# A change to a kernel

A Trainium2 kernel in Tile for eight cores. Each change is traced through the code before it is run; then its result is given, and at the end why.

## The inputs

From the reference program:

~~~python
D_MODEL = 2048
BATCH = 1
SEQ = 512
DEPTH = 1
CHUNK = 64
Q_BLOCK = 128
MIX_WIDTH = D_MODEL
HG_WIDTH = MIX_WIDTH // 2
SB_WIDTH = MIX_WIDTH - HG_WIDTH
HG_HEAD_DIM = 128
HG_HEADS = HG_WIDTH // HG_HEAD_DIM
SB_HEAD_DIM = 128
SB_HEADS = SB_WIDTH // SB_HEAD_DIM
D_FF = -(-(8 * D_MODEL) // (3 * 256)) * 256
IN_COLS = 4 * HG_WIDTH + 3 * SB_WIDTH
IN_SPLITS = (HG_WIDTH, 2 * HG_WIDTH, 3 * HG_WIDTH, 4 * HG_WIDTH,
             4 * HG_WIDTH + SB_WIDTH, 4 * HG_WIDTH + 2 * SB_WIDTH)
N_MOD = 6
EPS = 1e-6
TINY = 1e-30
kernel_name = "hymba_hgrn2_stickbreaking_adaln_trunk"
_drawn_inputs = setup_float32
def setup_float32(seed: int = 0) -> dict:
    key = jax.random.key(0)
    ks = jax.random.split(key, 16)
    f32 = jnp.float32
    def normal(k, shape, scale):
        return jax.random.normal(k, shape, f32) * scale
    def gain(k, shape):
        return 1.0 + 0.02 * jax.random.normal(k, shape, f32)
    return {
        'x': normal(ks[0], (BATCH, SEQ, D_MODEL), 1.0),
        'c': normal(ks[1], (BATCH, D_MODEL), 1.0),
        'norm1_g': gain(ks[2], (DEPTH, D_MODEL)),
        'w_in': normal(ks[3], (DEPTH, D_MODEL, IN_COLS), D_MODEL ** -0.5),
        'hg_lb_logits': normal(ks[4], (DEPTH, HG_WIDTH), 0.5),
        'hg_out_g': gain(ks[5], (DEPTH, HG_WIDTH)),
        'sb_q_g': gain(ks[6], (DEPTH, SB_HEAD_DIM)),
        'sb_k_g': gain(ks[7], (DEPTH, SB_HEAD_DIM)),
        'sb_out_g': gain(ks[8], (DEPTH, SB_WIDTH)),
        'w_out': normal(ks[9], (DEPTH, MIX_WIDTH, D_MODEL), MIX_WIDTH ** -0.5),
        'norm2_g': gain(ks[10], (DEPTH, D_MODEL)),
        'w_ffn_in': normal(ks[11], (DEPTH, D_MODEL, 2 * D_FF), D_MODEL ** -0.5),
        'w_ffn_out': normal(ks[12], (DEPTH, D_FF, D_MODEL), D_FF ** -0.5),
        'w_ada': normal(ks[13], (DEPTH, D_MODEL, N_MOD * D_MODEL), 0.5 * D_MODEL ** -0.5),
        'b_ada': normal(ks[14], (DEPTH, N_MOD * D_MODEL), 0.01),
    }
def setup_float32(seed=0):
    import zlib
    import numpy as np
    out = dict(_drawn_inputs(seed))
    spreads = {}
    factors = {'norm1_g': 8.0,
     'hg_out_g': 8.0,
     'sb_q_g': 8.0,
     'sb_k_g': 8.0,
     'sb_out_g': 8.0,
     'norm2_g': 8.0,
     'b_ada': 4.489}
    for name, (base, spread) in spreads.items():
        noise = np.random.default_rng([zlib.crc32(name.encode()), seed]).standard_normal(out[name].shape)
        drawn = base * np.exp(spread * noise) if base else spread * noise
        out[name] = jnp.asarray(drawn.astype(out[name].dtype))
    for name, factor in factors.items():
        out[name] = (out[name] * factor).astype(out[name].dtype)
    return out
def setup_inputs():
    return {k: jnp.asarray(v).astype(jnp.bfloat16) for k, v in setup_float32(0).items()}
~~~

## The kernel

This version passes the check below.

~~~python
import numpy as np
import ml_dtypes
import concourse.bass as bass
import concourse.tile as tile
from concourse import mybir
BF = mybir.dt.bfloat16
F32 = mybir.dt.float32
F16 = mybir.dt.float16
U16 = mybir.dt.uint16
AF = mybir.ActivationFunctionType
OP = mybir.AluOpType
D = 2048
T = 512
FF = 5632
FFC = FF // 8
EPS = 1e-6
LN_TINY = -69.07755278982137
LEVELS = (128, 64, 32, 16, 8, 4, 2, 1)
SMALL = (16, 8, 4, 2, 1, 0)
SYNC = mybir.DependencyInfo(mybir.DependencyClass.Sync, mybir.DependencyReason.DATA)
GROUP = [list(range(8))]
def input_shard_spec():
    return {}
def _constants():
    p = np.arange(128)[:, None]
    q = np.arange(128)[None, :]
    ident = (p == q).astype(np.float32)
    neg_tri = -(p >= q).astype(np.float32)
    neg_mask = np.where(p >= q, -30000.0, 0.0)
    strict = (p < q).astype(np.float32)
    s = np.arange(128)[:, None] % 32
    t = np.arange(32)[None, :]
    lm = []
    for h in SMALL:
        if h == 0:
            lm.append(s == t)
        else:
            lm.append((s // (2 * h) == t // (2 * h)) & (s % (2 * h) < h) & (t % (2 * h) >= h))
    lm = np.concatenate([m.astype(np.float32) for m in lm], axis=1)
    return np.concatenate([ident, neg_tri, neg_mask, strict, lm], axis=1).astype(ml_dtypes.bfloat16)
def kernel(tc, ins, outs):
    nc = tc.nc
    V, S, G, PE, SP = nc.vector, nc.scalar, nc.gpsimd, nc.tensor, nc.sync
    out = outs[0]
    pid = nc.partition_id()
    table = nc.inline_tensor(_constants(), name="ctab")
    from contextlib import ExitStack
    es = ExitStack()
    with es:
        es.enter_context(tc.manual_schedule(engines={mybir.EngineType.PE, mybir.EngineType.SP}))
        P0 = es.enter_context(tc.sbuf_pool(name="p0", bufs=1))
        PA_cm = tc.sbuf_pool(name="pa", bufs=1)
        pa = PA_cm.__enter__()
        PM_cm = tc.sbuf_pool(name="pm", bufs=1)
        PM = PM_cm.__enter__()
        PS = es.enter_context(tc.psum_pool(name="ps", bufs=1))
        BUFS = {"mm": 3, "mx": 4, "acc": 1}
        def ps(shape, dt, tag, name):
            return PS.tile(shape, dt, tag=tag, bufs=BUFS[tag], name=name)
        def after(load, inst):
            tc.add_manual_dep(load.ins, inst.ins.name, SYNC, reason="keep the DMA engines free for the exchange")
        consts = P0.tile([128, 4 * 128 + 192], BF, name="consts")
        ident_t = P0.tile([128, 128], BF, name="ident")
        ident = ident_t[:]
        G.memset(ident, 1.0)
        G.affine_select(ident, ident, pattern=[[-1, 128]], compare_op=OP.is_equal, fill=0.0, base=0, channel_multiplier=1)
        neg_tri = consts[:, 128:256]
        neg_mask = consts[:, 256:384]
        strict = consts[:, 384:512]
        lmask = consts[:, 512:704].rearrange("p (l t) -> p l t", l=6)
        ones = P0.tile([128, 128], BF, name="ones")
        neg1 = P0.tile([128, 128], F16, name="neg1")
        half = P0.tile([128, 384], F16, name="half")
        ident_h, neg_tri_h, neg_mask_h = half[:, 0:128], half[:, 128:256], half[:, 256:384]
        onecol = P0.tile([128, 1], F32, name="onecol")
        G.memset(onecol[:], 1.0)
        eps = P0.tile([128, 1], F32, name="eps")
        identf = P0.tile([128, 128], F32, name="identf")
        G.memset(eps[:], EPS)
        G.memset(ones[:], 1.0)
        G.memset(neg1[:], -1.0)
        wout = P0.tile([128, 16, 256], BF, name="wout")
        G.memset(wout[:, 0:2, :], 0.0)
        every_o = P0.tile([128, 2, 8, 512], BF, name="every_o")
        every_x = P0.tile([128, 2, 8, 512], BF, name="every_x")
        every_mod = P0.tile([128, 8, 4], F32, name="every_mod")
        every_sh2 = P0.tile([128, 8, 2], BF, name="every_sh2")
        st_all = P0.tile([8, 2, 2, 256], BF, name="st_all")
        vb = P0.tile([6, 256], BF, name="vb")
        n1rows = P0.tile([2, 128], BF, name="n1rows")
        vrows = P0.tile([6, 128], BF, name="vrows")
        VB = P0.tile([128, 14], F32, name="VB")
        VT = P0.tile([128, 6], F32, name="VT")
        modv = P0.tile([128, 12], F32, name="modv")
        A2 = P0.tile([128, 2], F32, name="A2")
        xoT = P0.tile([128, 2, T], BF, name="xoT")
        xo = P0.tile([128, 4, 256], BF, name="xo")
        g2bc = P0.tile([128, 256], F32, name="g2bc")
        csil = P0.tile([128, 16], BF, name="csil")
        crows = P0.tile([16, 128], BF, name="crows")
        SP.dma_start(out=crows[:], in_=ins["c"][0].rearrange("(a p) -> a p", p=128))
        S.dma_start(out=vb[:], in_=ins["b_ada"][0].rearrange("(j x) -> j x", j=6)[:, bass.ds(pid * 256, 256)])
        S.dma_start(out=n1rows[:], in_=ins["norm1_g"][0, bass.ds(pid * 256, 256)].rearrange("(a p) -> a p", p=128))
        S.preload_act_table_set("natural_log_exp_and_others")
        cc_cm = tc.collective(
            replica_groups=GROUP,
            shared_outs=[every_mod[:], every_sh2[:], every_o[:], every_x[:], st_all[:]],
            sems=12)
        cc = cc_cm.__enter__()
        MOD, SH2, ST0, OO, XX = 0, 1, 2, 4, 8
        def gather(coll, dst, src, sem, pattern="R p f -> S p R f"):
            coll.remote_dma_broadcast_einops(dst, src, remote_sem=coll.sems[sem], repeat=pattern)
            coll.wait_inc(coll.sems[sem], 16, acquire=[dst])
        xt = [pa.tile([128, D], BF, tag="xt", bufs=4, name=f"xt{tb}") for tb in range(4)]
        w1 = pa.tile([128, 16, 7, 128], BF, name="w1")
        hT = pa.tile([128, 16, T], BF, name="hT")
        w_src = ins["w_in"][0].rearrange("(k p) c -> p k c", p=128)
        order = [1, 0, 5, 4, 2, 6, 3]
        ada_src = ins["w_ada"][0].rearrange("(k p) c -> p k c", p=128)
        ada = {}
        def load_ada(j, pool=pa, tag="ada", bufs=3):
            ada[j] = pool.tile([128, 16, 256], BF, tag=tag, bufs=bufs, name=f"ada{j}")
            return SP.dma_start(out=ada[j][:], in_=ada_src[:, :, bass.ds(pid * 256 + j * D, 256)])
        def load_w(c):
            return SP.dma_start(out=w1[:, :, c, :], in_=w_src[:, :, bass.ds(pid * 128 + order[c] * 1024, 128)])
        for tb in range(4):
            SP.dma_start(out=xt[tb][:], in_=ins["x"][0, tb * 128:(tb + 1) * 128, :])
        load_ada(1)
        load_ada(0)
        load_w(0)
        PTs = []
        for H in range(2):
            t = PM.tile([128, 2, 128], BF, name=f"PT{H}")
            G.memset(t[:], 0.0)
            PTs.append(t)
        pvc = ps([128, 16], BF, "acc", "pvc")
        PE.transpose(pvc[:], crows[:], ident[0:16, 0:16])
        cT = P0.tile([128, 16], F32, name="cT")
        V.tensor_copy(cT[:], pvc[:])
        ce = P0.tile([128, 16], F32, name="ce")
        S.activation(ce[:], cT[:], AF.Exp, scale=-1.0)
        V.tensor_scalar(ce[:], ce[:], 1.0, None, OP.add)
        V.reciprocal(ce[:], ce[:])
        csilf = P0.tile([128, 16], F32, name="csilf")
        V.tensor_tensor(csil[:], ce[:], cT[:], OP.mult)
        G.tensor_copy(csilf[:], csil[:])
        V.tensor_copy(identf[:], ident)
        pv = ps([128, 14], BF, "acc", "pv")
        for i in range(2):
            PE.transpose(pv[:, 6 * i:6 * i + 6], vb[:, i * 128:(i + 1) * 128], ident[0:6, 0:6])
        PE.transpose(pv[:, 12:14], n1rows[:], ident[0:2, 0:2])
        V.tensor_copy(VB[:], pv[:])
        n1g = VB[:, 12:14]
        b_of = lambda j: VB[:, 0:12].rearrange("p (i j) -> p j i", j=6)[:, j, :]
        n2g, hg_g, sb_g, sbk_g = VT[:, 0:2], VT[:, 2:3], VT[:, 3:4], VT[:, 5:6]
        sbq_g = P0.tile([128, 1], F32, name="sbq_g")
        def mod_sum(j, acc, ks):
            for k in ks:
                if k == 0:
                    V.tensor_scalar(acc[:], ada[j][:, 0, :], csilf[:, 0:1], None, OP.mult)
                else:
                    V.scalar_tensor_tensor(acc[:], ada[j][:, k, :], csilf[:, k:k + 1], acc[:], OP.mult, OP.add)
        def mod_finish(j, acc):
            pm = ps([128, 2], F32, "mx", f"pm{j}")
            for i in range(2):
                PE.matmul(pm[:, i:i + 1], lhsT=acc[:, i * 128:(i + 1) * 128], rhs=onecol[:], start=True, stop=True)
            V.tensor_tensor(modv[:, 2 * j:2 * j + 2], pm[:], b_of(j), OP.add)
            return modv[:, 2 * j:2 * j + 2]
        def mod_steps(j, done=None, dst=None):
            pm = ps([128, 2], F32, "mx", f"pm{j}")
            for i in range(2):
                for k in range(16):
                    PE.matmul(pm[:, i:i + 1], lhsT=ada[j][:, k, i * 128:(i + 1) * 128], rhs=csil[:, k:k + 1],
                              start=k == 0, stop=k == 15)
                    yield
            dst = modv[:, 2 * j:2 * j + 2] if dst is None else dst
            gates["mod", j] = V.tensor_tensor(dst, pm[:], b_of(j), OP.add)
            if done:
                done(dst)
        def mod(j, dst=None):
            for _ in mod_steps(j, dst=dst):
                pass
            return modv[:, 2 * j:2 * j + 2] if dst is None else gates["mod", j]
        fillers = []
        def fill(n=2):
            for _ in range(n):
                if not fillers:
                    return
                try:
                    next(fillers[0])
                except StopIteration:
                    fillers.pop(0)
        def flush():
            while fillers:
                fill()
        junk = PM.tile([128, D], BF, name="junk")
        rs = {}
        gates = {}
        wrm = ps([128, 2, 256], F32, "acc", "wrm")
        def warm(n):
            for _ in range(n):
                PE.matmul(wrm[:], lhsT=ones[:], rhs=wout[:, 0:2, :], start=True, stop=True)
        def x_squares(tb):
            ss = PM.tile([128, 1], F32, tag="ss", bufs=4, name=f"ss{tb}")
            if tb % 2 == 0:
                S.activation(junk[:], xt[tb][:], AF.Square, accum_out=ss[:])
            else:
                xv = xt[tb][:].rearrange("p (a f) -> p a f", a=8)
                V.scalar_tensor_tensor(hT[:, 0:8, 256:512] if tb == 1 else hT[:, 8:16, 256:512], xv, 1.0, xv,
                                       OP.mult, OP.mult, accum_out=ss[:])
            rs[tb] = ss
        def x_rstd(tb):
            r = PM.tile([128, 1], F32, tag="rs", bufs=4, name=f"r{tb}")
            S.activation(r[:], rs[tb][:], AF.Ln, bias=eps[:], scale=1.0 / D)
            S.activation(r[:], r[:], AF.Exp, scale=-0.5)
            rs[tb] = r
        def x_scale(tb):
            V.tensor_scalar(xt[tb][:], xt[tb][:], rs[tb][:], None, OP.mult)
        def transposes(H, kg):
            pt = ps([128, 4, 256], BF, "mx", f"pt{H}{kg}")
            for kk in range(4):
                for tb in range(2):
                    PE.transpose(pt[:, kk, tb * 128:(tb + 1) * 128], xt[2 * H + tb][:, (kg * 4 + kk) * 128:(kg * 4 + kk + 1) * 128], ident)
            rs["pt", H, kg] = pt
        def evacuate(H, kg):
            dst = hT[:, kg * 4:kg * 4 + 4, H * 256:(H + 1) * 256]
            if kg % 2 == 0:
                S.activation(dst, rs["pt", H, kg][:], AF.Copy)
            else:
                V.tensor_copy(dst, rs["pt", H, kg][:])
        send_mod = P0.tile([128, 4], F32, name="send_mod")
        ET = mybir.EngineType
        with tc.manual_schedule(engines={ET.PE, ET.SP, ET.DVE, ET.Activation}):
            warm(12)
            x_squares(0)
            x_rstd(0)
            x_squares(1)
            x_scale(0)
            x_squares(2)
            x_rstd(1)
            x_scale(1)
            x_squares(3)
            x_rstd(2)
            x_scale(2)
            for kg in range(4):
                transposes(0, kg)
            evacuate(0, 0)
            x_rstd(3)
            evacuate(0, 1)
            x_scale(3)
            evacuate(0, 2)
            evacuate(0, 3)
            sc1 = mod(1)
            V.scalar_tensor_tensor(send_mod[:, 0:2], sc1, 1.0, n1g, OP.add, OP.mult)
            for kg in range(3):
                transposes(1, kg)
                evacuate(1, kg)
            sent = mod(0, send_mod[:, 2:4])
            transposes(1, 3)
            evacuate(1, 3)
        gather(cc, every_mod[:], send_mod[:], MOD)
        warm(3)
        after(load_w(1), sent)
        SP.dma_start(out=consts[:], in_=table[:, :])
        G.tensor_copy(half[:], consts[:, 0:384])
        for c in range(2, 4):
            load_w(c)
        SP.dma_start(out=vrows[0:2, :], in_=ins["norm2_g"][0, bass.ds(pid * 256, 256)].rearrange("(a p) -> a p", p=128))
        SP.dma_start(out=vrows[2:3, :], in_=ins["hg_out_g"][0:1, bass.ds(pid * 128, 128)])
        SP.dma_start(out=vrows[3:4, :], in_=ins["sb_out_g"][0:1, bass.ds(pid * 128, 128)])
        SP.dma_start(out=vrows[4:5, :], in_=ins["sb_q_g"][0:1, :])
        SP.dma_start(out=vrows[5:6, :], in_=ins["sb_k_g"][0:1, :])
        for c in range(4, 7):
            load_w(c)
        SP.dma_start(out=wout[:], in_=ins["w_out"][0].rearrange("(k p) c -> p k c", p=128)[:, :, bass.ds(pid * 256, 256)])
        SP.dma_start(out=xo[:], in_=ins["x"][0].rearrange("(a p) c -> p a c", p=128)[:, :, bass.ds(pid * 256, 256)])
        load_ada(2)
        load_ada(4)
        load_ada(3)
        for k in range(16):
            a1, s1 = every_mod[:, k // 2, (k % 2):(k % 2) + 1], every_mod[:, k // 2, 2 + (k % 2):3 + (k % 2)]
            if k % 3 == 1:
                S.activation(hT[:, k, :], hT[:, k, :], AF.Identity, bias=s1, scale=a1)
            else:
                V.tensor_scalar(hT[:, k, :], hT[:, k, :], a1, s1, OP.mult, OP.add)
        def proj(p, c, lo, hi, ks=range(16)):
            for k in ks:
                PE.matmul(p, lhsT=w1[:, k, c, :], rhs=hT[:, k, lo:hi], start=k == 0, stop=k == 15)
                fill()
        st = {}
        def silu(dst, p, n, nm):
            a = PM.tile([128, n], F32, tag=f"sa{n}", bufs=1 if n == 512 else 2, name=f"sa{nm}")
            V.tensor_scalar(a[:], p[:], -1.0, 40.0, OP.mult, OP.min)
            S.activation(a[:], a[:], AF.Exp)
            S.activation(a[:], a[:], AF.Ln, bias=1.0)
            S.activation(a[:], a[:], AF.Exp, scale=-1.0)
            V.tensor_tensor(dst, p[:], a[:], OP.mult)
        pf = ps([128, T], F32, "mm", "pf")
        proj(pf[:], 0, 0, T)
        a = PM.tile([128, T], F32, name="fa")
        S.activation(a[:], pf[:], AF.Abs)
        S.activation(a[:], a[:], AF.Exp, scale=-1.0)
        S.activation(a[:], a[:], AF.Ln, bias=1.0)
        mn = PM.tile([128, T], F32, name="mn")
        V.tensor_scalar(mn[:], pf[:], LN_TINY, 0.0, OP.max, OP.min)
        kx = PM.tile([128, T], F32, name="kx")
        V.tensor_scalar(kx[:], pf[:], -1.0, 0.0, OP.mult, OP.min)
        b = PM.tile([128, T], F32, name="b")
        for H in range(2):
            sl = slice(H * 256, (H + 1) * 256)
            V.tensor_tensor_scan(b[:, sl], mn[:, sl], a[:, sl], 0.0, OP.add, OP.subtract)
        G.tensor_tensor(kx[:], kx[:], a[:], OP.subtract)
        kk = PM.tile([128, T], BF, name="kk")
        S.activation(kk[:], kx[:], AF.Exp)
        pq = ps([128, T], F32, "mm", "pq")
        proj(pq[:], 1, 0, T)
        qa = PM.tile([128, T], BF, name="qa")
        silu(qa[:], pq, T, "q")
        KQ = {}
        for lg in range(2):
            E = PM.tile([128, 4, T], BF, name=f"E{lg}")
            for l2 in range(2):
                Dl = pa.tile([128, 2, T], F32, tag="xt", bufs=4, name=f"D{lg}{l2}")
                for ll in range(2):
                    h = LEVELS[lg * 4 + l2 * 2 + ll]
                    bv = b[:].rearrange("p (n two h) -> p n two h", two=2, h=h)
                    dv = Dl[:, ll, :].rearrange("p (n two h) -> p n two h", two=2, h=h)
                    anchor = bv[:, :, 0, h - 1:h].to_broadcast([128, 256 // h, h])
                    eng = G if ll else V
                    eng.tensor_tensor(dv[:, :, 0, :], anchor, bv[:, :, 0, :], OP.subtract)
                    eng.tensor_tensor(dv[:, :, 1, :], bv[:, :, 1, :], anchor, OP.subtract)
                S.activation(E[:, l2 * 2:l2 * 2 + 2, :], Dl[:], AF.Exp)
                for ll in range(2):
                    l = lg * 4 + l2 * 2 + ll
                    h = LEVELS[l]
                    ev = E[:, l2 * 2 + ll, :].rearrange("p (n two h) -> p n two h", two=2, h=h)
                    for two, m in ((0, kk), (1, qa)):
                        mv = m[:].rearrange("p (n two h) -> p n two h", two=2, h=h)
                        V.tensor_tensor(ev[:, :, two, :], ev[:, :, two, :], mv[:, :, two, :], OP.mult)
                    KQ[l] = E[:, l2 * 2 + ll, :]
        e = PM.tile([128, 256], BF, name="eA")
        S.activation(e[:], b[:, 0:256], AF.Exp, bias=b[:, 255:256], scale=-1.0)
        kA = PM.tile([128, 256], BF, name="kA")
        G.tensor_tensor(kA[:], e[:], kk[:, 0:256], OP.mult)
        e = PM.tile([128, 256], BF, name="eB")
        S.activation(e[:], b[:, 256:512], AF.Exp)
        qB = PM.tile([128, 256], BF, name="qB")
        G.tensor_tensor(qB[:], e[:], qa[:, 256:512], OP.mult)
        def hg_scores(H):
            o0 = H * 256
            sc = ps([128, 320], F32, "mx", f"sc{H}")
            PE.matmul(sc[:, 0:128], lhsT=KQ[0][:, o0:o0 + 128], rhs=KQ[0][:, o0 + 128:o0 + 256], start=True, stop=True)
            for bl in range(2):
                o = o0 + bl * 128
                PE.matmul(sc[0:64, 128 + bl * 64:192 + bl * 64], lhsT=KQ[1][:, o:o + 64], rhs=KQ[1][:, o + 64:o + 128], start=True, stop=True)
            for bl in range(2):
                for g in range(2):
                    o = o0 + bl * 128 + 64 * g
                    PE.matmul(sc[64 * g:64 * g + 32, 256 + bl * 32:288 + bl * 32], lhsT=KQ[2][:, o:o + 32],
                              rhs=KQ[2][:, o + 32:o + 64], start=True, stop=True)
            sm = ps([128, 6, 2, 32], F32, "mx", f"sm{H}")
            for li, h in enumerate(SMALL):
                for bl in range(2):
                    for g in range(4):
                        o = o0 + bl * 128 + g * 32
                        lh = KQ[3 + li][:, o:o + 32] if h else kk[:, o:o + 32]
                        rh = KQ[3 + li][:, o:o + 32] if h else qa[:, o:o + 32]
                        PE.matmul(sm[32 * g:32 * g + 32, li, bl, :], lhsT=lh, rhs=rh, start=True, stop=True, tile_position=(0, 32 * g))
            s128 = PM.tile([128, 128], BF, tag="s128", bufs=2, name=f"s128{H}")
            S.activation(s128[:], sc[:, 0:128], AF.Copy)
            PT = PTs[H]
            S.activation(PT[0:64, :, 64:128], sc[0:64, 128:256].rearrange("p (b t) -> p b t", b=2), AF.Copy)
            for g in range(2):
                S.activation(PT[64 * g:64 * g + 32, :, 64 * g + 32:64 * g + 64],
                             sc[64 * g:64 * g + 32, 256:320].rearrange("p (b t) -> p b t", b=2), AF.Copy)
            m = PM.tile([128, 6, 2, 32], BF, tag="m6", bufs=1, name=f"m6{H}")
            for bl in range(2):
                V.tensor_tensor(m[:, :, bl, :], sm[:, :, bl, :], lmask, OP.mult)
            V.tensor_tensor(m[:, 0:3], m[:, 0:3], m[:, 3:6], OP.add)
            V.tensor_tensor(m[:, 0], m[:, 0], m[:, 1], OP.add)
            for g in range(4):
                V.tensor_tensor(PT[32 * g:32 * g + 32, :, 32 * g:32 * g + 32], m[32 * g:32 * g + 32, 0], m[32 * g:32 * g + 32, 2], OP.add)
            st["s128", H] = s128
        def value(tb, mid=None):
            pv2 = ps([128, 256], F32, "mm", f"pvv{tb}")
            for k in range(16):
                PE.matmul(pv2[:], lhsT=hT[:, k, tb * 128:(tb + 1) * 128], rhs=w1[:, k, 4:6, :], start=k == 0, stop=k == 15)
                fill()
                if mid and k in mid:
                    mid[k]()
            v = PM.tile([128, 2, 128], BF, name=f"v{tb}")
            S.activation(v[:], pv2[:].rearrange("p (a d) -> p a d", a=2), AF.Copy)
            st["v", tb] = v
        def norm_sq(po, nm):
            sq = PM.tile([128, 256], BF, tag="hsq", bufs=2, name=f"hsq{nm}")
            S.activation(sq[:], po[:], AF.Square)
            return sq
        def norm_scale(sq, nm):
            pn = ps([128, 256], F32, "mx", f"pn{nm}")
            PE.matmul(pn[:], lhsT=ones[:], rhs=sq[:], start=True, stop=True)
            r = PM.tile([128, 256], F32, tag="hr", bufs=2, name=f"hr{nm}")
            S.activation(r[:], pn[:], AF.Ln, bias=eps[:], scale=1.0 / 128)
            S.activation(r[:], r[:], AF.Exp, scale=-0.5)
            return r
        oS = [PM.tile([128, 2, 256], BF, name=f"oS{H}") for H in range(2)]
        def send_o(H, m):
            gather(cc, every_o[:, H, :, m * 256:(m + 1) * 256], oS[H][:, m, :], OO + 2 * H + m)
        def hg_carry():
            pc = ps([128, 2, 256], F32, "mx", "pc256")
            for bl in range(2):
                PE.matmul(pc[:, bl, :], lhsT=kA[:, bl * 128:(bl + 1) * 128], rhs=qB[:], start=True, stop=True)
            c256 = PM.tile([128, 2, 256], BF, name="c256")
            S.activation(c256[:], pc[:], AF.Copy)
            st["c256"] = c256
        def hg_av(H):
            po = ps([128, 256], F32, "acc", f"pohg{H}")
            if H == 1:
                for bl in range(2):
                    PE.matmul(po[:], lhsT=st["v", bl][:, 0, :], rhs=st["c256"][:, bl, :], start=bl == 0, stop=True, skip_group_check=True)
            for bl in range(2):
                PE.matmul(po[:, bl * 128:(bl + 1) * 128], lhsT=st["v", 2 * H + bl][:, 0, :], rhs=PTs[H][:, bl, :], start=H == 0, stop=True, skip_group_check=True)
            PE.matmul(po[:, 128:256], lhsT=st["v", 2 * H][:, 0, :], rhs=st["s128", H][:], start=False, stop=True, skip_group_check=True)
            st["hg", H] = po, norm_sq(po, f"hg{H}")
        def hg_out(H):
            po, sq = st["hg", H]
            t = PM.tile([128, 256], F32, tag="hgt", bufs=2, name=f"hgt{H}")
            V.scalar_tensor_tensor(t[:], po[:], hg_g, st["sg", H][:], OP.mult, OP.mult)
            r = norm_scale(sq, f"hg{H}")
            V.tensor_tensor(oS[H][:, 0, :], t[:], r[:], OP.mult)
            send_o(H, 0)
        def gate_g(H):
            pg = ps([128, 256], F32, "mm", f"pg{H}")
            proj(pg[:], 6, H * 256, H * 256 + 256)
            sg = PM.tile([128, 256], F32, name=f"sg{H}")
            silu(sg[:], pg, 256, f"g{H}")
            st["sg", H] = sg
        knT = PM.tile([128, T], BF, name="knT")
        qnT = PM.tile([128, T], BF, name="qnT")
        def kq_proj(H, a):
            if a == 0:
                st["pkq", H] = ps([128, 2, 256], F32, "mm", f"pkq{H}")
            p = st["pkq", H]
            proj(p[:, a, :], 2 + a, H * 256, H * 256 + 256)
            if a == 1:
                sq = PM.tile([128, 2, 256], BF, tag="kqs", bufs=1, name=f"kqs{H}")
                S.activation(sq[:], p[:], AF.Square)
                st["kqs", H] = sq
        def kq_norm(H):
            p = st["pkq", H]
            pn = ps([128, 2, 256], F32, "mx", f"pnkq{H}")
            PE.matmul(pn[:], lhsT=ones[:], rhs=st["kqs", H][:], start=True, stop=True)
            r = PM.tile([128, 2, 256], F32, tag="kqr", bufs=1, name=f"kqr{H}")
            S.activation(r[:], pn[:], AF.Ln, bias=eps[:], scale=1.0 / 128)
            S.activation(r[:], r[:], AF.Exp, scale=-0.5)
            for a, gain, dst in ((0, sbk_g, knT), (1, sbq_g[:], qnT)):
                V.scalar_tensor_tensor(dst[:, H * 256:(H + 1) * 256], p[:, a, :], gain, r[:, a, :], OP.mult, OP.mult)
        def sb_groups(H):
            blocks = [(kb, max(0, kb - 2 * H) * 128) for kb in range(2 * H + 2)]
            res = []
            for i in range(0, len(blocks), 2):
                off, grp = 0, []
                for kb, q0 in blocks[i:i + 2]:
                    grp.append((kb, q0, 256 - q0, off))
                    off += 256 - q0
                res.append((grp, off))
            return res
        def sb_z(H):
            info = []
            for gi, (grp, W) in enumerate(sb_groups(H)):
                pz = ps([128, 512], F32, "mx", f"pz{H}{gi}")
                for kb, q0, n, off in grp:
                    PE.matmul(pz[:, off:off + n], lhsT=knT[:, kb * 128:(kb + 1) * 128], rhs=qnT[:, H * 256 + q0:H * 256 + 256],
                              start=True, stop=True)
                zb = PM.tile([128, 512], F16, tag="zb", bufs=3, name=f"zb{H}{gi}")
                V.tensor_scalar(zb[:, 0:W], pz[:, 0:W], 60000.0, -60000.0, OP.min, OP.max)
                ab = PM.tile([128, 512], F16, tag="ab", bufs=2, name=f"ab{H}{gi}")
                V.tensor_scalar(ab[:, 0:W].bitcast(U16), zb[:, 0:W].bitcast(U16), 0x7FFF, None, OP.bitwise_and)
                L = PM.tile([128, 512], F16, tag="L", bufs=3, name=f"L{H}{gi}")
                V.tensor_scalar(L[:, 0:W], zb[:, 0:W], 0.0, None, OP.max)
                az = PM.tile([128, 512], F32, tag="az", bufs=1, name=f"az{H}{gi}")
                S.activation(az[:, 0:W], ab[:, 0:W], AF.Exp, scale=-1.0)
                sp = PM.tile([128, 512], F16, tag="sp", bufs=2, name=f"sp{H}{gi}")
                S.activation(sp[:, 0:W], az[:, 0:W], AF.Ln, bias=1.0)
                V.tensor_tensor(L[:, 0:W], L[:, 0:W], sp[:, 0:W], OP.add)
                for kb, q0, n, o in grp:
                    if kb >= 2 * H:
                        V.tensor_tensor(L[:, o:o + 128], L[:, o:o + 128], strict, OP.mult)
                info.append((zb, L))
            st["z", H] = info
        def sb_weights(H, gi):
            groups, info = sb_groups(H), st["z", H]
            flat = [(kb, q0, n, info[g][1], o) for g, (grp, _) in enumerate(groups) for kb, q0, n, o in grp]
            grp, W = groups[gi]
            zb, L = info[gi]
            px = ps([128, 512], F32, "mx", f"px{H}{gi}")
            for kb, q0, n, o in grp:
                sub = [(px[:, o:o + n], ident_h, zb[:, o:o + n])]
                if kb >= 2 * H:
                    sub.append((px[:, o:o + 128], ident_h, neg_mask_h))
                sub.append((px[:, o:o + n], neg_tri_h, L[:, o:o + n]))
                for kb2, q2, n2, L2, o2 in flat:
                    if kb2 > kb:
                        sub.append((px[:, o + q2 - q0:o + q2 - q0 + n2], neg1[:], L2[:, o2:o2 + n2]))
                for i, (d, l, r) in enumerate(sub):
                    PE.matmul(d, lhsT=l, rhs=r, start=i == 0, stop=True, skip_group_check=True)
            A = PM.tile([128, 512], BF, tag="A", bufs=2, name=f"A{H}{gi}")
            S.activation(A[:, 0:W], px[:, 0:W], AF.Exp)
            st["A", H, gi] = A
        def sb_av(H):
            po = ps([128, 256], F32, "mm", f"posb{H}")
            first = True
            groups = sb_groups(H)
            for gi in reversed(range(len(groups))):
                for kb, q0, n, o in groups[gi][0]:
                    PE.matmul(po[:, q0:256], lhsT=st["v", kb][:, 1, :], rhs=st["A", H, gi][:, o:o + n], start=first,
                              stop=True, skip_group_check=True)
                    first = False
            st["sb", H] = po, norm_sq(po, f"sb{H}")
        def sb_out(H):
            po, sq = st["sb", H]
            r = norm_scale(sq, f"sb{H}")
            gates["o", H] = V.scalar_tensor_tensor(oS[H][:, 1, :], po[:], sb_g, r[:], OP.mult, OP.mult)
            send_o(H, 1)
        kq_proj(0, 0)
        kq_proj(0, 1)
        kq_proj(1, 0)
        pvl = ps([128, 6], BF, "mx", "pvl")
        PE.transpose(pvl[:], vrows[:], ident[0:6, 0:6])
        V.tensor_copy(VT[:], pvl[:])
        V.tensor_scalar(sbq_g[:], VT[:, 4:5], 128.0 ** -0.5, None, OP.mult)
        kq_norm(0)
        kq_proj(1, 1)
        value(0, {3: lambda: sb_z(0)})
        kq_norm(1)
        gate_g(0)
        hg_scores(0)
        sb_z(1)
        sb_weights(0, 0)
        value(1)
        hg_scores(1)
        sb_av(0)
        hg_av(0)
        def set_A2(sc2):
            V.scalar_tensor_tensor(A2[:], sc2, 1.0, n2g, OP.add, OP.mult)
        def set_sh2(sh2):
            send_sh2 = P0.tile([128, 2], BF, name="send_sh2")
            V.tensor_copy(send_sh2[:], sh2)
            gather(cc, every_sh2[:], send_sh2[:], SH2)
        fillers.append(mod_steps(2))
        value(2, {7: lambda: sb_out(0), 9: lambda: hg_out(0)})
        fillers.append(mod_steps(4, set_A2))
        gate_g(1)
        hg_carry()
        fillers.append(mod_steps(3, set_sh2))
        value(3)
        sb_weights(1, 1)
        hg_av(1)
        sb_weights(1, 0)
        hg_out(1)
        pxo = ps([128, 2, T], BF, "mx", "pxo")
        for i in range(2):
            for tb in range(4):
                PE.transpose(pxo[:, i, tb * 128:(tb + 1) * 128], xo[:, tb, i * 128:(i + 1) * 128], ident)
        sb_av(1)
        V.tensor_copy(xoT[:], pxo[:])
        sb_out(1)
        flush()
        PM_cm.__exit__(None, None, None)
        PA_cm.__exit__(None, None, None)
        PB = es.enter_context(tc.sbuf_pool(name="pb", bufs=1, reuse_waits="tile"))
        wgs = [PB.tile([128, 16, 2, n], BF, name=f"wg{lo}") for lo, n in ((0, 256), (256, 256))]
        wg2 = PB.tile([128, 16, 384], BF, name="wg512")
        x2T = PB.tile([128, 2, T], F32, name="x2T")
        x2b = PB.tile([128, 2, T], BF, name="x2b")
        x2tok = PB.tile([128, 4, 256], BF, name="x2tok")
        wo = PB.tile([128, 8, 5, 256], BF, name="wo")
        woh = PB.tile([128, 4, 256], BF, name="woh")
        act_all = PB.tile([128, 5, 8, T], BF, name="act_all")
        acth = PB.tile([128, 8, T], BF, name="acth")
        f_src = ins["w_ffn_in"][0].rearrange("(k p) c -> p k c", p=128)
        def load_wg(n, gu):
            lo = 256 * n
            return SP.dma_start(out=wgs[n][:, :, gu, :], in_=f_src[:, :, bass.ds(pid * FFC + gu * FF + lo, 256)])
        def load_wg2(at, src, n):
            return SP.dma_start(out=wg2[:, :, at:at + n], in_=f_src[:, :, bass.ds(pid * FFC + src, n)])
        after(load_wg(0, 0), gates["o", 0])
        load_wg(0, 1)
        def w_out(H, parts):
            sl = slice(H * 256, (H + 1) * 256)
            if 0 in parts:
                st["x2g", H] = PB.tile([128, 2, 256], BF, name=f"x2g{H}")
                st["x2sq", H] = PB.tile([128, 2, 256], BF, name=f"x2sq{H}")
                st["pw", H] = [ps([128, 256], F32, "mm", f"pw{H}{i}") for i in range(2)]
            for i, m in [(i, m) for i in range(2) for m in parts]:
                pw = st["pw", H][i]
                for R in range(8):
                    PE.matmul(pw[:], lhsT=wout[:, m * 8 + R, i * 128:(i + 1) * 128], rhs=every_o[:, H, R, m * 256:(m + 1) * 256],
                              start=m == 0 and R == 0, stop=m == 1 and R == 7)
                    fill()
                if m == 1:
                    x2g, sq = st["x2g", H], st["x2sq", H]
                    V.scalar_tensor_tensor(x2T[:, i, sl], pw[:], modv[:, 4 + i:5 + i], xoT[:, i, sl], OP.mult, OP.add)
                    gates["x", H] = V.tensor_scalar(x2g[:, i, :], x2T[:, i, sl], A2[:, i:i + 1], None, OP.mult)
                    gather(cc, every_x[:, H, :, i * 256:(i + 1) * 256], x2g[:, i, :], XX + 2 * H + i)
                    S.activation(sq[:, i, :], x2T[:, i, sl], AF.Square)
                    S.activation(x2b[:, i, sl], x2T[:, i, sl], AF.Copy)
        def send_stats(H):
            pst = ps([1, 256], F32, "mx", f"pst{H}")
            for i in range(2):
                PE.matmul(pst[:], lhsT=ones[:, 0:1], rhs=st["x2sq", H][:, i, :], start=i == 0, stop=i == 1)
            stv = PB.tile([1, 2, 256], BF, name=f"stv{H}")
            S.activation(stv[:, 0], pst[:], AF.Copy)
            gates["st", H] = V.tensor_tensor(stv[:, 1], pst[:], stv[:, 0], OP.subtract)
            gather(cc, st_all[:, H].rearrange("p a f -> p (a f)"), stv[:].rearrange("p a f -> p (a f)"), ST0 + H, "R p f -> S (R p) f")
        def make_x2tok(tb):
            px2 = ps([128, 256], BF, "mx", f"px2{tb}")
            for i in range(2):
                PE.transpose(px2[:, i * 128:(i + 1) * 128], x2b[:, i, tb * 128:(tb + 1) * 128], ident)
            V.tensor_copy(x2tok[:, tb, :], px2[:])
        with tc.manual_schedule(engines={ET.PE, ET.SP, ET.DVE, ET.Activation}):
            w_out(0, (0, 1))
        w_out(1, (0,))
        make_x2tok(0)
        send_stats(0)
        make_x2tok(1)
        flush()
        with tc.manual_schedule(engines={ET.PE, ET.SP, ET.DVE, ET.Activation}):
            w_out(1, (1,))
        def late_loads():
            after(load_wg(1, 0), gates["st", 1])
            load_wg(1, 1)
            load_wg2(0, 512, 192)
            load_wg2(256, FF + 512, 128)
            load_wg2(192, FF + 640, 64)
            o_src = ins["w_ffn_out"][0].rearrange("(r f) c -> r f c", r=8)
            for R in range(8):
                SP.dma_start(out=wo[:, R], in_=o_src[R, 0:640, bass.ds(pid * 256, 256)].rearrange("(i p) c -> p i c", p=128))
            h_src = ins["w_ffn_out"][0].rearrange("(b two f) c -> two f b c", two=2, f=FFC)
            for a2 in range(2):
                SP.dma_start(out=woh[64 * a2:64 * a2 + 64], in_=h_src[a2, 640:704, :, bass.ds(pid * 256, 256)])
        rbc = P0.tile([128, T], F32, name="rbc")
        sbc = P0.tile([128, T], F32, name="sbc")
        sh2f = P0.tile([128, 8, 2], F32, name="sh2f")
        xc = every_o
        def row_scale(H):
            prs = ps([128, 256], F32, "mx", f"prs{H}")
            for a2 in range(2):
                PE.matmul(prs[:], lhsT=ones[0:8, :], rhs=st_all[:, H, a2], start=a2 == 0, stop=a2 == 1)
            r = rbc[:, H * 256:(H + 1) * 256]
            q = sbc[:, H * 256:(H + 1) * 256]
            S.activation(r, prs[:], AF.Ln, bias=eps[:], scale=1.0 / D)
            S.activation(q, r, AF.Exp, scale=0.5)
            S.activation(r, r, AF.Exp, scale=-0.5)
        def add_shift():
            for n, k in enumerate(KO):
                c = (k % 2) * 256
                dst, src, s2 = xc[:, :, k // 2, c:c + 256], every_x[:, :, k // 2, c:c + 256], sbc[:].rearrange("p (a t) -> p a t", a=2)
                V.scalar_tensor_tensor(dst, s2, sh2f[:, k // 2, k % 2:k % 2 + 1], src, OP.mult, OP.add)
        bias = P0.tile([128, 12], F32, name="fbias")
        def ffn_w(i, g):
            if i >= 4:
                lo = 128 if i == 5 else 256 * g
                return lambda k: wg2[:, k, lo:lo + 128]
            wt, o = wgs[i // 2], (i % 2) * 128
            return lambda k: wt[:, k, g, o:o + 128]
        def bias_steps(i):
            n = 2 if i < 5 else 1
            pb = ps([128, 2], F32, "acc", f"pb{i}")
            for g in range(n):
                w = ffn_w(i, g)
                for k in range(16):
                    PE.matmul(pb[:, g:g + 1], lhsT=w(k), rhs=every_sh2[:, k // 2, (k % 2):(k % 2) + 1], start=k == 0, stop=k == 15)
                    yield
            S.activation(bias[:, 2 * i:2 * i + n], pb[:, 0:n], AF.Copy)
        KO = [2 * r for r in range(8)] + [2 * r + 1 for r in range(8)]
        def ffn_half(p, i, g, H, nf=1):
            w = ffn_w(i, g)
            for n, k in enumerate(KO):
                PE.matmul(p[:, H * 256:(H + 1) * 256], lhsT=w(k), rhs=every_x[:, H, k // 2, (k % 2) * 256:(k % 2) * 256 + 256],
                          start=n == 0, stop=n == 15)
                fill(nf)
        def ffn_full(i, g, tag):
            w = ffn_w(i, g)
            p = ps([128, T], F32, tag, f"pf{i}{g}")
            for n, k in enumerate(KO):
                PE.matmul(p[:].rearrange("p (a t) -> p a t", a=2), lhsT=w(k),
                          rhs=xc[:, :, k // 2, (k % 2) * 256:(k % 2) * 256 + 256], start=n == 0, stop=n == 15)
                fill()
            return p
        pfs = {}
        for i in range(2):
            for g in range(2):
                pfs[i, g] = ps([128, T], F32, "mm" if 2 * i + g < 3 else "mx", f"pf{i}{g}")
                ffn_half(pfs[i, g], i, g, 0)
                if (i, g) == (0, 0):
                    send_stats(1)
                    late_loads()
                if (i, g) == (0, 1):
                    row_scale(0)
                    row_scale(1)
                    make_x2tok(2)
                    make_x2tok(3)
        ada[5] = wout
        SP.dma_start(out=wout[:], in_=ada_src[:, :, bass.ds(pid * 256 + 5 * D, 256)])
        V.tensor_copy(sh2f[:], every_sh2[:])
        add_shift()
        for i in range(2):
            fillers.append(bias_steps(i))
            for g in range(2):
                ffn_half(pfs[i, g], i, g, 1, 1)
            flush()
        every_out = every_x[:].rearrange("p a r f -> p (a r f)").rearrange("p (b r c) -> p b r c", b=4, r=8)
        cc_cm.__exit__(None, None, None)
        cc2 = es.enter_context(tc.collective(
            replica_groups=GROUP, shared_outs=[act_all[:], acth[:], every_x[:]], sems=11))
        def ffn_act(i, pgt, pup):
            M = 128 if i < 5 else 64
            g1t = PB.tile([M, T], F32, tag="g1t", bufs=2, name=f"g1t{i}")
            u1t = PB.tile([M, T], F32, tag="u1t", bufs=2, name=f"u1t{i}")
            at = PB.tile([M, T], BF, tag="at", bufs=3, name=f"at{i}")
            V.tensor_tensor(g1t[:], pgt, rbc[0:M, :], OP.mult)
            V.tensor_tensor(u1t[:], pup, rbc[128 - M:, :] if M == 64 else rbc[:], OP.mult)
            if i < 2:
                S.activation(g1t[:], g1t[:], AF.Silu, bias=bias[:, 2 * i:2 * i + 1])
                V.scalar_tensor_tensor(at[:], u1t[:], bias[:, 2 * i + 1:2 * i + 2], g1t[:], OP.add, OP.mult)
            else:
                S.activation(g1t[:], g1t[:], AF.Silu)
                V.tensor_tensor(at[:], u1t[:], g1t[:], OP.mult)
            gather(cc2, act_all[:, i] if i < 5 else acth[0:64], at[:], i)
        def late_g2():
            g2 = modv[:, 10:12]
            g2h = PB.tile([128, 2, 2], BF, name="g2h")
            V.tensor_copy(g2h[:, 0], g2)
            V.tensor_tensor(g2h[:, 1], g2, g2h[:, 0], OP.subtract)
            st["g2h"] = g2h
        def spread_g2():
            pg2 = ps([128, 256], F32, "acc", "pg2")
            for i in range(2):
                for a2 in range(2):
                    PE.matmul(pg2[:, i * 128:(i + 1) * 128], lhsT=st["g2h"][:, a2, i:i + 1].to_broadcast([128, 128]), rhs=ident,
                              start=a2 == 0, stop=a2 == 1)
            V.tensor_copy(g2bc[:], pg2[:])
        acc5 = PB.tile([128, 256], F32, name="acc5")
        with tc.manual_schedule(engines={ET.PE, ET.SP, ET.DVE}):
            for i in range(2):
                ffn_act(i, pfs[i, 0][:], pfs[i, 1][:])
            for i in (2, 3, 5, 4):
                tag = "mx" if i == 2 else "mm"
                pgt = ffn_full(i, 0, tag)
                if i == 5:
                    ffn_act(i, pgt[0:64], pgt[64:128])
                    S.dma_start(out=acth[64:128].rearrange("p (b two) t -> p b two t", two=2)[:, :, 0, :],
                                in_=acth[0:64].rearrange("p (b two) t -> p b two t", two=2)[:, :, 1, :])
                else:
                    if i == 4:
                        mod_finish(5, acc5)
                        late_g2()
                    pup = ffn_full(i, 1, tag)
                    ffn_act(i, pgt[:], pup[:])
                if i in (2, 3):
                    mod_sum(5, acc5, range(8) if i == 2 else range(8, 16))
        def ffn_out(py, tb, blocks, lo=0, hi=256):
            for i in blocks:
                for R in range(4 if i == 5 else 8):
                    lh = acth[:, 2 * R, tb * 128:(tb + 1) * 128] if i == 5 else act_all[:, i, R, tb * 128:(tb + 1) * 128]
                    rh = woh[:, R, lo:hi] if i == 5 else wo[:, R, i, lo:hi]
                    PE.matmul(py[:], lhsT=lh, rhs=rh, start=i == 0 and R == 0, stop=i == 4 and R == 7)
        def finish(py, tb, sem, lo=0, hi=256):
            t = PB.tile([128, hi - lo], F32, tag=f"yt{hi - lo}", bufs=2, name=f"yt{tb}{lo}")
            V.tensor_tensor(t[:], py[:], g2bc[:, lo:hi], OP.mult)
            y = PB.tile([128, hi - lo], BF, tag=f"y{hi - lo}", bufs=2, name=f"y{tb}{lo}")
            V.tensor_tensor(y[:], t[:], x2tok[:, tb, lo:hi], OP.add)
            gather(cc2, every_out[:, tb, :, lo:hi], y[:], sem)
            if hi == 256:
                SP.dma_start(out=out[0, tb * 128:(tb + 1) * 128, :], in_=every_out[:, tb].rearrange("p r c -> p (r c)"))
        pys = [ps([128, 256], F32, "mm", f"py{tb}") for tb in range(2)]
        with tc.manual_schedule(engines={mybir.EngineType.PE, mybir.EngineType.SP, mybir.EngineType.DVE}):
            ffn_out(pys[0], 0, (0, 1, 2, 3, 5))
            spread_g2()
            ffn_out(pys[1], 1, (0, 1, 2, 3, 5))
            for tb in range(2):
                ffn_out(pys[tb], tb, (4,))
                finish(pys[tb], tb, 6 + tb)
            py = ps([128, 256], F32, "mm", "py2")
            ffn_out(py, 2, (0, 1, 2, 3, 5, 4))
            finish(py, 2, 8)
            for a2 in range(2):
                py = ps([128, 128], F32, "mm", f"py3{a2}")
                ffn_out(py, 3, (0, 1, 2, 3, 5, 4), a2 * 128, a2 * 128 + 128)
                finish(py, 3, 9 + a2, a2 * 128, a2 * 128 + 128)
~~~

## The check

Each version is built for the chip and then run in the instruction-level simulator with its race detector on. The run must end, and the outputs must be finite and agree with the reference within bounds. A version can fail by a data race, a semaphore race, a deadlock, NaN or inf, wrong values, a read of memory that it has not written, or a refusal by the build. The simulator fills memory that was never written with NaN and refuses most reads of bytes that still belong to an earlier tile. Tile gives a tile its slot at its first write; tiles of one tag take their slots in the order in which the code first writes them, while other ready work may be reordered; a deadlock over slots is found when the kernel is built. The race detector takes semaphore waits and drains, with what follows from them, as order. Queue order serves between TensorE's matmuls and transposes, except in the row-tile case below; on another engine it does not order a compute instruction's write after an earlier compute instruction's read, whatever the distance. It also counts as data races, when nothing orders them, two engines on one PSUM bank and 32-partition quadrant, reads included; two matmuls from different row tiles of one tiling mode into one bank and quadrant; and two Pool instructions in which different Q7 cores both read or both write the same 16 partitions, the cores being counted from each operand's start partition. A wait on an engine's compute instruction covers its earlier compute instructions. Most reads of SBUF or PSUM bytes last written under another tensor's name are refused, padding included.

## Change 1, to the kernel above

~~~diff
--- before.py
+++ after.py
@@ -42,7 +42,6 @@
     nc = tc.nc
     V, S, G, PE, SP = nc.vector, nc.scalar, nc.gpsimd, nc.tensor, nc.sync
     out = outs[0]
-    pid = nc.partition_id()
     table = nc.inline_tensor(_constants(), name="ctab")
     from contextlib import ExitStack
     es = ExitStack()
@@ -99,6 +98,10 @@
         csil = P0.tile([128, 16], BF, name="csil")
         crows = P0.tile([16, 128], BF, name="crows")
         SP.dma_start(out=crows[:], in_=ins["c"][0].rearrange("(a p) -> a p", p=128))
+        xt = [pa.tile([128, D], BF, tag="xt", bufs=4, name=f"xt{tb}") for tb in range(4)]
+        for tb in range(4):
+            SP.dma_start(out=xt[tb][:], in_=ins["x"][0, tb * 128:(tb + 1) * 128, :])
+        pid = nc.partition_id()
         S.dma_start(out=vb[:], in_=ins["b_ada"][0].rearrange("(j x) -> j x", j=6)[:, bass.ds(pid * 256, 256)])
         S.dma_start(out=n1rows[:], in_=ins["norm1_g"][0, bass.ds(pid * 256, 256)].rearrange("(a p) -> a p", p=128))
         S.preload_act_table_set("natural_log_exp_and_others")
@@ -111,7 +114,6 @@
         def gather(coll, dst, src, sem, pattern="R p f -> S p R f"):
             coll.remote_dma_broadcast_einops(dst, src, remote_sem=coll.sems[sem], repeat=pattern)
             coll.wait_inc(coll.sems[sem], 16, acquire=[dst])
-        xt = [pa.tile([128, D], BF, tag="xt", bufs=4, name=f"xt{tb}") for tb in range(4)]
         w1 = pa.tile([128, 16, 7, 128], BF, name="w1")
         hT = pa.tile([128, 16, T], BF, name="hT")
         w_src = ins["w_in"][0].rearrange("(k p) c -> p k c", p=128)
@@ -123,8 +125,6 @@
             return SP.dma_start(out=ada[j][:], in_=ada_src[:, :, bass.ds(pid * 256 + j * D, 256)])
         def load_w(c):
             return SP.dma_start(out=w1[:, :, c, :], in_=w_src[:, :, bass.ds(pid * 128 + order[c] * 1024, 128)])
-        for tb in range(4):
-            SP.dma_start(out=xt[tb][:], in_=ins["x"][0, tb * 128:(tb + 1) * 128, :])
         load_ada(1)
         load_ada(0)
         load_w(0)
@@ -133,7 +133,11 @@
             t = PM.tile([128, 2, 128], BF, name=f"PT{H}")
             G.memset(t[:], 0.0)
             PTs.append(t)
-        pvc = ps([128, 16], BF, "acc", "pvc")
+        wrm = ps([128, 2, 256], F32, "acc", "wrm")
+        def warm(n):
+            for _ in range(n):
+                PE.matmul(wrm[:], lhsT=ones[:], rhs=wout[:, 0:2, :], start=True, stop=True)
+        pvc = ps([128, 16], BF, "mm", "pvc")
         PE.transpose(pvc[:], crows[:], ident[0:16, 0:16])
         cT = P0.tile([128, 16], F32, name="cT")
         V.tensor_copy(cT[:], pvc[:])
@@ -145,7 +149,8 @@
         V.tensor_tensor(csil[:], ce[:], cT[:], OP.mult)
         G.tensor_copy(csilf[:], csil[:])
         V.tensor_copy(identf[:], ident)
-        pv = ps([128, 14], BF, "acc", "pv")
+        warm(13)
+        pv = ps([128, 14], BF, "mm", "pv")
         for i in range(2):
             PE.transpose(pv[:, 6 * i:6 * i + 6], vb[:, i * 128:(i + 1) * 128], ident[0:6, 0:6])
         PE.transpose(pv[:, 12:14], n1rows[:], ident[0:2, 0:2])
@@ -196,10 +201,6 @@
         junk = PM.tile([128, D], BF, name="junk")
         rs = {}
         gates = {}
-        wrm = ps([128, 2, 256], F32, "acc", "wrm")
-        def warm(n):
-            for _ in range(n):
-                PE.matmul(wrm[:], lhsT=ones[:], rhs=wout[:, 0:2, :], start=True, stop=True)
         def x_squares(tb):
             ss = PM.tile([128, 1], F32, tag="ss", bufs=4, name=f"ss{tb}")
             if tb % 2 == 0:
@@ -231,7 +232,6 @@
         send_mod = P0.tile([128, 4], F32, name="send_mod")
         ET = mybir.EngineType
         with tc.manual_schedule(engines={ET.PE, ET.SP, ET.DVE, ET.Activation}):
-            warm(12)
             x_squares(0)
             x_rstd(0)
             x_squares(1)
~~~

### Trace

1. The hunks, in order.
- `pid = nc.partition_id()` leaves the top of `kernel`.
- It returns after the `crows` load and the four `xt` loads on SP; the `xt` list (pool `pa`, tag "xt", bufs=4) is now made there.
- The old `xt` list and the old loads are deleted.
- `wrm` and `warm` move ahead of `pvc`; `wrm` keeps tag "acc" (1 buffer), and `pvc` goes from "acc" to "mm" (3 buffers).
- `warm(13)` is added before `pv`, and `pv` goes from "acc" to "mm".
- The old `wrm`/`warm` definition is deleted.
- `warm(12)` at the head of the manual block is deleted; the later `warm(3)` stays.

2. Is `pid` used before its new line? Between the old and new place stand the constants, the memsets, the tile() calls, the `crows` load and the `xt` loads `ins["x"][0, tb * 128:(tb + 1) * 128, :]`. None names `pid`. The first use is `S.dma_start(out=vb[:], ... bass.ds(pid * 256, 256))`, after it. `load_ada` and `load_w` are called later still. Closed by that `vb` line.

3. Are `pa`, `D` and `BF` defined where `xt` now stands? `pa = PA_cm.__enter__()` comes near the top of the block, ahead of P0's tiles. The four tiles take the four "xt" slots at first write, by the four SP loads; nothing else of tag "xt" is written before `D00`, far later. The order of first writes in `pa` changes: formerly xt0..3, then ada1; now the same. Sizes are unchanged, so space is unchanged.

4. Does moving the loads ahead of `tc.collective(...)` matter? The collective's `shared_outs` are `every_mod`, `every_sh2`, `every_o`, `every_x` and `st_all`. None is `xt`. Plain loads of `crows` already stood before it. The SP queue order becomes crows, x0..x3, then ada1, ada0, w1 chunk 0: the same SP sequence, as `vb` and `n1rows` are issued by S. The partition id read falls after the x loads on the SP stream; it yields register values used only by later instructions. How `partition_id` lowers is not printed; nothing printed makes its place depend on being first.

5. PSUM count: BUFS gives 3 + 4 + 1 = 8 banks. `wrm` is [128, 2, 256] F32, 512 × 4 = 2048 bytes, one bank. `pvc` is 16 × 2 = 32 bytes and `pv` 28 bytes, each padded to a bank in "mm". Eight banks remain, within PSUM's eight.

6. Slot order on "mm", by first write: pvc, pv, pf, pq, pkq0, ... Previously pf, pq, pkq0 took the three slots. Now pf takes the third, pq waits for the release of pvc and pkq0 for pv. pvc's last reader is `V.tensor_copy(cT[:], pvc[:])`; pv's is `V.tensor_copy(VB[:], pv[:])`. Both come well before `proj(pf...)`. The old code put the tags through one "acc" slot: pvc, pv, wrm, then pohg0. Now "acc" holds wrm, then pohg0.

7. Deadlock on "acc"? wrm is last accessed by `warm(3)` after `gather(cc, every_mod[:]...)`; pohg0 is first written in `hg_av(0)`, later in PE order. No "acc" tile is requested between: mod uses "mx", x transposes "mx". `wrm` has no reader, and its release depends on PE writes only. Closed by `po = ps([128, 256], F32, "acc", f"pohg{H}")` being after.

8. Slot cycle for "mm" on PE, which is manually ordered: pvc transpose, warm ×13, pv transposes, mod(1). The pv copy on V needs only vb, n1rows and ident. Does vb's load depend on PE? No; it is an S DMA. The 13 warm matmuls need `ones` and `wout[:, 0:2, :]`, both G memsets issued earlier. No cycle.

9. Are the warm operands written before the moved reads? `G.memset(ones[:], 1.0)` and `G.memset(wout[:, 0:2, :], 0.0)` stand before `cc`; each warm rhs is [128, 2, 256], 512 columns, one bank, bf16 operands. The full `wout` load follows `warm(3)` in code, so Tile holds that write behind the reads. The data is zero and nobody reads wrm. Closed.

10. Could stale `has_written` bits reach a new user of a bank? pf begins with `start=k == 0`, clearing the bank over 128 partitions; pq and pkq0 likewise. By the Trainium skill's PSUM page a first_mm clears the bits of the whole bank over the quadrants written, so the earlier transposes leave nothing. For pkq, `proj` on halves a=0 and a=1 runs one after the other, so the second start does not break an open group. pohg0 in the old wrm bank starts with `start=H == 0` for each half; that is as before, since wrm preceded it already.

11. pv: transposes at `pv[:, 6*i:6*i+6]` and `pv[:, 12:14]`, counts 6, 6, 2, even, offsets 0, 12 and 24 bytes, all word aligned. PSUM page pairs elements two at a time; every pair is whole. pvc has 16 elements.

12. Bank collisions: pvc's copy on V runs while PE writes wrm. Formerly the single bank serialised them; now wrm lies in another bank, since two live tiles never share one. pv likewise sits beside pvc in a separate slot.

13. Removed `warm(12)`: does anything wait on it? `x_squares(0)` reads xt[0], not wrm. `wrm` is first written by the new 13, outside the inner manual block but under the outer PE manual schedule, so PE order is code order. V and S are not manual there, and Tile's dependencies order them.

14. Forecast: no fault found. The riskiest change is the reuse of "mm" slots by pq and pkq0, closed by the copies into `cT` and `VB` preceding. What remains is the unseen lowering of the partition id after SP DMAs. A pass is expected.

Verdict before the run: it passes the check (chance of passing: 90 in 100).

### Result

The version passed the check.

## Why change 1 passed

A near version deadlocked:

~~~text
concourse.bass_interp.DeadlockException: Deadlock detected!
Tile pv_200 (needed by I-201, InstMatmult from kernel.py::155) is waiting for a slot of tag 'acc' of pool 'ps' (bufs=1); all of that tag's slots are held by wrm_174.
If the tiles on a line above must be live at the same time, raise bufs= for their tag or give some of them another tag.
Core 0, ins I-202, InstMatmult from kernel.py::155 deadlocked waiting for instruction I-201, InstMatmult from kernel.py::155 to start in instruction I-202
Core 0, ins I-203, InstMatmult from kernel.py::156 deadlocked waiting for instruction I-202, InstMatmult from kernel.py::155 to start in instruction I-203
[cut]
~~~

From that version to this one:

~~~diff
--- before.py
+++ after.py
@@ -138,5 +138,5 @@
             for _ in range(n):
                 PE.matmul(wrm[:], lhsT=ones[:], rhs=wout[:, 0:2, :], start=True, stop=True)
-        pvc = ps([128, 16], BF, "acc", "pvc")
+        pvc = ps([128, 16], BF, "mm", "pvc")
         PE.transpose(pvc[:], crows[:], ident[0:16, 0:16])
         cT = P0.tile([128, 16], F32, name="cT")
@@ -151,5 +151,5 @@
         V.tensor_copy(identf[:], ident)
         warm(13)
-        pv = ps([128, 14], BF, "acc", "pv")
+        pv = ps([128, 14], BF, "mm", "pv")
         for i in range(2):
             PE.transpose(pv[:, 6 * i:6 * i + 6], vb[:, i * 128:(i + 1) * 128], ident[0:6, 0:6])
~~~

The fragile place is the single "acc" bank, since `BUFS` gives that tag one buffer. `wrm` used to be first written by `warm(12)`, after the pv transposes, and last by `warm(3)`. Between them no tile took "acc". The change starts `wrm` earlier, with `warm(13)` ahead of `pv`, and `warm(3)` still writes the same tile after `gather(cc, every_mod[:]...)`. So `wrm` holds the slot across the pv transposes, and PE, manually scheduled, meets those first.

The near version left `pv` on "acc". The message says pv_200 waits for a slot of tag 'acc' (bufs=1), all held by wrm_174, and that I-202 and I-203 wait behind I-201. The release of `wrm` needs `warm(3)`, queued behind those transposes on PE: a cycle. The rule, that a slot is given at first write and is not free while its tile has accesses to come, comes from the stated check and the message.

`pv = ps([128, 14], BF, "mm", "pv")` breaks it. "mm" has three buffers, and `pvc` and `pv` take two. Their readers, the copies into `cT` and `VB`, come before `pq` and `pkq0` reuse those slots, and `pf` takes the third. The next "acc" tile, `pohg0`, comes after `warm(3)`. The `pvc` move is likely not needed for this cycle, as `pvc` could free "acc" before `warm(13)`; not run.

On a chip. No chip run of this version is shown, and a pass in the simulator leaves that open.

The trace in hindsight. The forecast was right. Step 7 decided it: `wrm` lives until `warm(3)` and no "acc" tile is requested in between, which is the condition the near version broke. Steps 6 and 8 close the "mm" side.

Step 3 is false in "The order of first writes in `pa` changes": the order is xt0 to xt3, ada1, ada0, w1 before and after, as the same step then says. Step 14 ranks the "mm" reuse as riskiest, while the near run points to the "acc" slot of step 7.

Step 4 rested on the unprinted lowering of `partition_id`; the result settles that its new place passes the simulator.

To carry over. When a PSUM tile's first write is moved earlier while its last write stays, list every tile of the same tag first written in between on the in-order PE queue. With one buffer any such tile deadlocks the build.
